# Two transformer blocks with convolution, attention, retention and gated feed-forward layers

A Trainium2 kernel in Tile, and a series of changes to it. Each change is traced through the code, then its result is given.

The kernel keeps most activations feature-major in 51 reusable SBUF units, which `take` and `give` hand out from a first-in, first-out list, and it uses eight PSUM banks through `Cycle` objects. The fp32 products of the projections and the feed-forward layers are split into high and low `F32R` parts and formed on TensorE by three matmuls, as in `mm3`; ScalarE and VectorE evacuate the banks, and DMAs move weights and spilled tensors. In `mixer1` the generator `fill` interleaves projection and convolution work with attention, and `Norm` gathers squares per half and spreads the reciprocal root over a bank by transposes. The feed-forward layer runs seven block products per job in `Quads` and then four accumulation stages in `Down`, passing its hidden tensor through the DRAM tile `hd`. Semaphores generated from the order of accesses to each tile order the engines, so a value is safe when its last reader is issued before the next writer of the same unit or bank.

## The inputs

The reference program's inputs, by name, type and shape:

~~~text
x: float32 [1, 1024, 1024]
p: float32 [1, 1, 1024, 256]
g_mix: float32 [1, 1024]
w_in: float32 [1, 1024, 3072]
conv_w: float32 [1, 3, 512]
conv_b: float32 [1, 512]
q_norm_g: float32 [1, 64]
k_norm_g: float32 [1, 64]
g_out_conv: float32 [1, 512]
g_out_attn: float32 [1, 512]
w_out: float32 [1, 1024, 1024]
g_ffn: float32 [1, 1024]
w_gate: float32 [1, 1024, 2816]
w_up: float32 [1, 1024, 2816]
ffn_conv_w: float32 [1, 3, 2816]
ffn_conv_b: float32 [1, 2816]
w_down: float32 [1, 2816, 1024]
g_ple: float32 [1, 1024]
w_ple_gate: float32 [1, 1024, 1024]
w_ple_proj: float32 [1, 256, 1024]
norm1_w_2: float32 [1, 1024]
w_in_2: float32 [1, 1024, 2852]
q_norm_w_2: float32 [1, 64]
k_norm_w_2: float32 [1, 64]
kv_norm_w_2: float32 [1, 128]
w_uk_2: float32 [1, 128, 64]
w_uv_2: float32 [1, 128, 64]
rel_bias_2: float32 [32, 8]
ret_gn_w_2: float32 [1, 512]
ret_gn_b_2: float32 [1, 512]
w_out_2: float32 [1, 1024, 1024]
norm2_w_2: float32 [1, 1024]
w_gate_2: float32 [1, 1024, 2816]
w_up_2: float32 [1, 1024, 2816]
w_down_2: float32 [1, 2816, 1024]
~~~

## The kernel

This version passes the check below. Parts that the changes do not touch are left out, as marked.

~~~python
from contextlib import ExitStack
import concourse.bass as bass
from concourse import mybir
F32 = mybir.dt.float32
F32R = mybir.dt.float32r
I32 = mybir.dt.int32
BF16 = mybir.dt.bfloat16
AF = mybir.ActivationFunctionType
OP = mybir.AluOpType
AX = mybir.AxisListType
PSUM = bass.MemoryType.PSUM
DRAM = bass.MemoryType.DRAM
T = 1024
D = 1024
NK = 8
FF = 2816
NFF = 22
HALF = (slice(0, 512), slice(512, 1024))
BIG = 1.0e30
class Cycle:
    def __init__(self, items):
        self.items, self.n = items, 0
# ... lines 23 to 25 left out
class Ctx:
    def __init__(self, tc, ctx, n_units):
        self.tc, self.nc = tc, tc.nc
        self.sb = ctx.enter_context(tc.tile_pool(name="sb", bufs=1))
        self.small = ctx.enter_context(tc.tile_pool(name="small", bufs=4))
        self.ps = ctx.enter_context(tc.tile_pool(name="ps", bufs=1, space=PSUM))
        self.dr = ctx.enter_context(tc.tile_pool(name="dr", bufs=1, space=DRAM))
# ... lines 33 to 38 left out
        self.bank = [self.ps.tile([128, 512], F32, name=f"m{i}") for i in range(8)]
        self.ring = Cycle(self.bank)
    def take(self):
        u = self.free_units.pop(0)
        self.n_taken = getattr(self, "n_taken", 0) + 1
        t = u.tile([128, 1024], F32, name=f"t{self.n_taken}")
        self.taken[id(t)] = (u, t)
        return t
    def take_last(self):
        self.free_units.insert(0, self.free_units.pop())
        return self.take()
    def takes(self, n):
        return [self.take() for _ in range(n)]
    def give(self, *us):
        for u in us:
            if isinstance(u, (list, tuple)):
                self.give(*u)
            else:
                self.free_units.append(self.taken.pop(id(u))[0])
    def slot(self):
        i = self.wn
        self.wn += 1
        return self.wraw[i % 2], self.whi[i % 4], self.wlo[i % 4]
    def load(self, src, cols=1024):
        s = self.slot()
        self.nc.sync.dma_start(s[0][:, :cols], src)
        return s
    def weights(self, src, cols=1024, eng=None):
        raw, hi, lo = self.early.pop(0) if self.early else self.load(src, cols)
        self.split(raw[:, :cols], hi[:, :cols], lo[:, :cols], eng)
        return hi.bitcast(F32R), lo.bitcast(F32R)
    def split(self, x, hi, lo, eng=None):
        self.nc.scalar.activation(hi.bitcast(F32R), x, AF.Copy)
        (eng or self.nc.vector).tensor_tensor(lo.bitcast(F32R), x, hi, OP.subtract)
def mm3(nc, out, w, a, first, last, skip=False):
    nc.tensor.matmul(out, w[0], a[0], start=first, stop=False, skip_group_check=skip)
    nc.tensor.matmul(out, w[0], a[1], start=False, stop=False, skip_group_check=skip)
    nc.tensor.matmul(out, w[1], a[0], start=False, stop=last, skip_group_check=skip)
def rsqrt(c, ss, n, scale, eps):
    nc = c.nc
    r = c.small.tile([128, 32], F32, name="rq")
# ... lines 80 to 82 left out
class Norm:
    def __init__(self, c, nfeat, gain, eps):
        self.c, self.nfeat, self.gain, self.eps = c, nfeat, gain, eps
        self.acc = None
        self.seen = [False, False]
    def add(self, x, h, tmp=None):
        c, s = self.c, HALF[h]
        if not self.seen[h]:
            self.seen[h] = True
            self.acc = c.take() if self.acc is None else self.acc
            c.nc.scalar.activation(self.acc[:, s], x[:, s], AF.Square)
            return
        t = c.take() if tmp is None else tmp
        c.nc.scalar.activation(t[:, s], x[:, s], AF.Square)
        c.nc.vector.tensor_tensor(self.acc[:, s], self.acc[:, s], t[:, s], OP.add)
        if tmp is None:
            c.give(t)
    def rstd(self, hs, ring):
        c = self.c
        nc = c.nc
        p, b = ring(), ring()
        n = 4 * len(hs)
        for j in range(n):
            o = hs[j // 4] * 512 + j % 4 * 128
            nc.tensor.matmul(p[:, j:j + 1], self.acc[:, o:o + 128], c.ones, start=True, stop=True)
        r = rsqrt(c, p[:, 0:n], n, 1.0 / self.nfeat, self.eps)
        for j in range(n):
            nc.tensor.transpose((b, p)[j // 4][:, j % 4 * 128:j % 4 * 128 + 128],
                                r[:, j:j + 1].to_broadcast([128, 128]), c.ident)
        return (b, p)[:len(hs)]
# ... lines 113 to 116 left out
    def one(self, x, k, hi, lo, h, rb, eng):
        c, s = self.c, HALF[h]
        t = c.take()
        c.nc.vector.scalar_tensor_tensor(t[:, s], x[:, s], self.gain[:, k:k + 1], rb, OP.mult, OP.mult)
        c.split(t[:, s], hi[:, s], lo[:, s], eng)
        c.give(t)
    def apply(self, xs, his, los, h, ring, rb=None):
        c = self.c
        rb = self.rstd((h,), ring)[0] if rb is None else rb
        for k, x in enumerate(xs):
            self.one(x, k, his[k], los[k], h, rb, c.nc.gpsimd if k % 2 else c.nc.vector)
        if h == 1:
            c.give(self.acc)
def pairs(his, los):
    return [(a.bitcast(F32R), b.bitcast(F32R)) for a, b in zip(his, los)]
def cols(p, s):
    return (p[0][:, s], p[1][:, s])
def conv_taps(nc, dst, src, w0, w1, s=slice(0, T)):
    for w, d in ((w1, 1), (w0, 2)):
        o = slice(max(s.start, d), s.stop)
# ... lines 137 to 145 left out
    def w(u, half):
        nc.sync.dma_start(c.pw[u][0].rearrange("p (k e) -> p k e", k=2)[:, :, half], src[u][:, :, half])
# ... lines 148 to 156 left out
def ple_proj(c, a, ring):
# ... lines 158 to 173 left out
    c.pp = c.dr.tile([8, 128, 1024], F32, name="pp")
# ... lines 175 to 191 left out
def head_rms(c, b, n, scale, bias):
# ... lines 193 to 195 left out
    r = c.small.tile([128, 16], F32, name="hr", bufs=2)
    nc.vector.tensor_reduce(r[:, 0:n], t[:, :n * 64].rearrange("p (g d) -> p g d", d=64), AX.X, OP.add)
    c.give(t)
    return rsqrt(c, r[:, 0:n], n, scale, bias)
def token_major(c, src, acts, ring, evac, n=256, eng=None):
    nc = c.nc
    w = [c.weights(src[i], cols=4 * n, eng=eng) for i in range(2)]
    for q in range(4):
        b = ring()
        for t in range(2):
            tok = slice((q * 2 + t) * 128, (q * 2 + t + 1) * 128)
            out = b[:, t * n:(t + 1) * n]
            for k in range(NK):
                wk = cols(w[k // 4], slice((k % 4) * n, (k % 4 + 1) * n))
                ah, al = cols(acts[k], tok)
                nc.tensor.matmul(out, ah, wk[0], start=k == 0, stop=False)
                nc.tensor.matmul(out, ah, wk[1], start=False, stop=False)
                nc.tensor.matmul(out, al, wk[0], start=False, stop=k == NK - 1)
            if t:
                evac(b, q)
            yield
def qkv_group(c, a, g, acts, ring):
    nc = c.nc
    def units(dst):
        if 2 * g not in dst:
            dst[2 * g], dst[2 * g + 1] = c.takes(2)
        return dst[2 * g], dst[2 * g + 1]
    def put(dst, scale, eps):
        def evac(b, q):
            us = units(dst)
            r = head_rms(c, b, 8, scale, eps).rearrange("p (t x h) -> p t x h", x=2, h=2)
            for x in range(2):
                o = us[x][:, q * 256:(q + 1) * 256].rearrange("p (t h d) -> p t h d", t=2, h=2)
                i = b.rearrange("p (t x h d) -> p t x h d", t=2, x=2, h=2)[:, :, x]
                nc.vector.tensor_tensor(o, i, r[:, :, x, :].unsqueeze(3).to_broadcast([128, 2, 2, 64]), OP.mult)
        return evac
    def put_v():
        def evac(b, q):
            us = units(c.v)
            for x in range(2):
                nc.scalar.activation(us[x][:, q * 256:(q + 1) * 256].rearrange("p (t e) -> p t e", t=2),
                                     b.rearrange("p (t x e) -> p t x e", t=2, x=2)[:, :, x], AF.Copy)
        return evac
    k, q, v = (token_major(c, a["w_qkv"][i], acts, ring, f) for i, f in (
        (2 + g, put(c.k, 1.0 / 64, 1e-6)), (g, put(c.q, 1.0, 64e-6)), (4 + g, put_v())))
    yield from chain((k, 4), (q, 4), (k, 4), (q, 4), (v, 8))
def conv_branch(c, a, acts, ring, norm):
    nc = c.nc
    cw, cb = c.vec["conv_w"], c.vec["conv_b"]
    for j in range(4):
        zc, u = c.takes(2)
        for part in (1, 2, 0):
            w = c.weights(a["w_conv"][part, j])
            for h in range(2):
                b, s = ring(), HALF[h]
                for k in range(NK):
                    mm3(nc, b, cols(w, slice(k * 128, k * 128 + 128)), cols(acts[k], s), k == 0, k == NK - 1)
                if part == 1:
                    nc.scalar.activation(zc[:, s], b, AF.Copy)
                elif part == 2:
                    nc.vector.tensor_tensor(u[:, s], b, zc[:, s], OP.mult)
                    nc.scalar.activation(zc[:, s], u[:, s], AF.Identity, bias=cb[:, j:j + 1],
                                         scale=cw[:, 8 + j:9 + j])
                    conv_taps(nc, zc, u, cw[:, j:j + 1], cw[:, 4 + j:5 + j], s)
                else:
                    nc.vector.tensor_tensor(zc[:, s], b, zc[:, s], OP.mult)
                    norm.add(zc, h, u)
                    nc.gpsimd.dma_start(c.yc[j][:, s], zc[:, s])
                    if h:
                        c.give(zc, u)
                yield
ROWS = (slice(0, 64), slice(64, 128))
def pack_pair(c, src, hp, gain, hi, lo, ring, both=()):
    nc = c.nc
    for h in range(2):
        b, s = ring(), HALF[h]
        for t in range(4):
            o = (4 * h + t) * 128
            nc.tensor.transpose(b[:, t * 128:(t + 1) * 128], src[hp][:, o:o + 128], c.ident)
        for e, r in enumerate(ROWS):
            nc.scalar.activation(hi[e][r, s].bitcast(F32R), b[r], AF.Copy, scale=gain[r])
            nc.vector.scalar_tensor_tensor(lo[e][0][lo[e][1], s].bitcast(F32R), b[r], gain[r], hi[e][r, s],
                                           OP.mult, OP.subtract)
            if both:
                nc.vector.tensor_copy(hi[e][ROWS[1 - e], s].bitcast(F32R), hi[e][r, s])
        if h:
            c.give(src[hp])
        yield
def pack_q(c, hp, gain, q, ring):
    return pack_pair(c, c.q, hp, gain, q, [(q[e], ROWS[1 - e]) for e in range(2)], ring)
class Attention:
    def __init__(self, c):
        self.c = c
        self.s, self.tr, self.out = Cycle(c.bank[2:5]), Cycle(c.bank[5:7]), Cycle(c.bank[7:8])
        self.st = {}
        self.first = Cycle(c.bank[5:8])
    def logits(self, hp, qi):
        c, nc = self.c, self.c.nc
        n = 128 * (qi + 1)
        q, k, kl = self.operands(hp)
# ... lines 296 to 298 left out
        for e, r in enumerate(self.low_rows):
            p, j = ps[e], (2 * hp + e) * 8 + qi
            bias = self.bias(2 * hp + e, qi, n)
            least, r2 = BIG * 10, c.small.tile([128, 2], F32, name="ar", bufs=8)
            for c0 in range(0, n, 512):
                m = min(512, n - c0)
                ch, b = slice(c0, c0 + max(256, m)), self.s()
                nc.tensor.matmul(b[:, :max(256, m)], q[e][:, t], k[e][:, ch], start=True, stop=False)
                nc.tensor.matmul(b[:, :max(256, m)], q[e][r, t], kl[r, ch], start=False, stop=True)
                lo = r2[:, c0 // 512:c0 // 512 + 1]
                nc.vector.tensor_tensor_reduce(p[:, c0:c0 + m], b[:, :m], bias[:, c0:c0 + m], 1.0, least,
# ... lines 310 to 313 left out
    def values(self, hp, qi):
# ... lines 315 to 319 left out
        for e in range(2):
            for g in range(0, qi + 1, 4):
# ... lines 322 to 326 left out
                d = ps[e][:, g * 128:(g + m) * 128]
                if g == 0 and qi % 2:
                    nc.vector.tensor_copy(d, tb[:, :m * 128])
                else:
                    nc.scalar.activation(d, tb[:, :m * 128], AF.Copy)
        for kb in range(qi + 1):
            for e, r in enumerate(ROWS):
                nc.tensor.matmul(o[r], self.v(2 * hp + e, kb), ps[e][:, kb * 128:(kb + 1) * 128],
                                 start=kb == 0, stop=kb == qi)
        c.give(ps)
        if qi % 4 == 3:
            rd = c.small.tile([128, 8], F32, name="rd", bufs=2).rearrange("p (e q) -> p e q", e=2)
# ... lines 339 to 341 left out
            for j in range(4):
                for e, r in enumerate(ROWS):
                    nc.tensor.matmul(rb[r, j * 128:(j + 1) * 128], rd[:, e, j:j + 1].to_broadcast([128, 64]),
                                     c.ident, start=True, stop=True)
# ... lines 346 to 363 left out
class Attention1(Attention):
# ... lines 365 to 371 left out
    def pack(self, hp):
        c = self.c
        k, kl = c.takes(2), c.take()
        yield from pack_pair(c, c.k, hp, c.vec["k_norm_g"], k, [(kl, r) for r in ROWS], self.first if hp == 0 else self.ring, both=True)
        q = c.takes(2)
        self.packs[hp] = q, k, kl
        yield from pack_q(c, hp, c.qg, q, self.first if hp == 0 else self.ring)
    def operands(self, hp):
        return self.packs[hp]
# ... lines 381 to 394 left out
    def finish(self, hp, half, o, rb):
        c, s = self.c, HALF[half]
        if half == 0:
            c.ya[hp] = c.take()
        y = c.ya[hp][:, s]
        c.nc.scalar.activation(y, rb, AF.Copy)
        c.nc.vector.tensor_tensor(y, o, y, OP.mult)
        if self.late is None:
            self.norm.add(c.ya[hp], half)
        else:
            self.late.append((c.ya[hp], half))
        if half:
            c.give(*self.packs[hp], c.v[hp])
def mixer1(c, a, h, xs, proj, norm_x):
    acts = pairs(*h)
    ring = Cycle(c.bank[0:2])
    tabs = c.takes(2)
    c.tab = Cycle(tabs)
    c.q, c.k, c.v, c.ya = {}, {}, {}, {}
    c.yc = [c.dr.tile([128, 1024], F32, name=f"yc{j}") for j in range(4)]
    def fill():
        yield from first
        norm_c = Norm(c, 512, c.vec["g_out_conv"], 1e-6)
        cv = conv_branch(c, a, acts, ring, norm_c)
        g1 = qkv_group(c, a, 1, acts, ring)
        for g, n in ((cv, 12), (g1, 24), (cv, 12)):
            for _ in range(n):
                next(g)
                yield
        next(cv, None)
        c.give(*h)
        yield from out_conv(c, a, ring, xs, norm_c, at)
        while len(c.ya) < 4:
            yield
        ya.extend(c.ya[i] for i in range(4))
        hi.extend(c.takes(4))
        lo.extend(c.takes(4))
        at.norm.apply(ya, hi, lo, 0, ring)
        yield
        yield from out_part(c, a["w_out"][1], pairs(hi, lo), ring, xs, (0,), norm, ws=ws, store=c.xf)
        rb.extend(norm.rstd((0,), ring))
    norm, ws = Norm(c, D, c.vec["g_ffn"], 1e-6), {}
    ya, hi, lo, rb = [], [], [], []
    first = qkv_group(c, a, 0, acts, ring)
    for i in range(17):
        next(first)
        if i in (1, 3):
            next(norm_x)
        if i >= 1:
            next(proj, None)
    filler = fill()
    at = Attention1(c, a, ring)
    for _ in at.pack(0):
        next(filler)
    at.run(filler, (2.08, 2.2, 2.5, 2.68))
    c.give(tabs)
    for _ in filler:
        pass
    ops = Operands(c, 4)
    at.norm.apply(ya, hi, lo, 1, Cycle(c.bank[2:4]))
    c.give(ya)
    ops.first(norm, xs, rb[0])
    quads = Quads(c, ops, hidden_pairs(a["w_gate"], a["w_up"]))
    for _ in out_part(c, a["w_out"][1], pairs(hi, lo), c.ring, xs, (1,), norm, ws=ws, store=c.xf):
        pass
    c.give(hi, lo)
    return quads, norm.last
def out_conv(c, a, ring, xs, n, at):
    nc = c.nc
    hi, lo = [], []
    rb = n.rstd((0, 1), ring)
    c.give(n.acc)
    for j in range(4):
        yc, p, l = c.takes(3)
        hi.append(p)
        lo.append(l)
        nc.sync.dma_start(yc, c.yc[j])
        for h in range(2):
            n.one(yc, j, p, l, h, rb[h], nc.gpsimd if h else nc.vector)
        c.give(yc)
        if j % 2:
            yield
    at.sums()
    yield from out_part(c, a["w_out"][0], pairs(hi, lo), ring, xs, (0, 1), load=a["xT"])
    c.give(hi, lo)
def out_part(c, src, acts, ring, xs, halves, norm=None, load=None, ks=range(4), ws=None, store=None):
    nc = c.nc
    n = len(ks)
    for u in range(4):
        if ws is None:
            w = c.weights(src[u][:, ks[0] * 256:(ks[0] + n) * 256], cols=n * 256)
        else:
            if u not in ws:
                ws[u] = c.weights(src[u])
            w = cols(ws[u], slice(ks[0] * 256, (ks[0] + n) * 256))
        for m in range(2):
            if load is not None:
                xs.append(c.take())
                nc.sync.dma_start(xs[-1], load[2 * u + m])
            for h in halves:
                b, s = ring(), HALF[h]
                for i in range(n):
                    mm3(nc, b, cols(w, slice(i * 256 + m * 128, i * 256 + m * 128 + 128)), cols(acts[ks[i]], s),
                        i == 0, i == n - 1)
                x = xs[2 * u + m]
                nc.vector.tensor_tensor(x[:, s], b, x[:, s], OP.add)
                if store is not None:
                    nc.sync.dma_start(store[2 * u + m][:, s], x[:, s])
                if norm is not None:
                    norm.add(x, h)
                yield
ORDER = (1, 2, 6, 7, 5, 4, 3)
LO, HI = slice(0, 512), slice(512, 1024)
class Operands:
# ... lines 509 to 511 left out
    def put(self, p, j, x, eng=None):
        t = self.u[p][j] = self.c.take()
        self.c.split(x, t[:, LO], t[:, HI], eng)
    def parts(self, p, j):
        t = self.u[p][j]
        return t[:, LO].bitcast(F32R), t[:, HI].bitcast(F32R)
    def scaled(self, out, x, k, rb):
        self.c.nc.vector.scalar_tensor_tensor(out, x, self.gain[:, k:k + 1], rb, OP.mult, OP.mult)
    def first(self, norm, xs, rb):
        c = self.c
        self.gain, self.xs = norm.gain, xs
        self.t = c.takes(self.n)
        for j, t in enumerate(self.t):
            for k, p, s in ((j, 1, LO), (j + self.n, 2, HI)):
                self.scaled(t[:, s], xs[k][:, LO], k, rb)
                self.put(p, j, t[:, s], c.nc.gpsimd)
    def second(self, rb, then):
        c = self.c
        tt = c.nc.vector.tensor_tensor
        self.t2 = c.takes(self.n)
        for j, v in enumerate(self.t2):
            for k, s in ((j, LO), (j + self.n, HI)):
                self.scaled(v[:, s], self.xs[k][:, HI], k, rb)
                c.give(self.xs[k])
            then(j)
        for j, (t, v) in enumerate(zip(self.t, self.t2)):
            tt(t[:, LO], v[:, LO], t[:, LO], OP.subtract)
            d = c.take()
            tt(d[:, LO], v[:, HI], t[:, LO], OP.subtract)
            tt(t[:, HI], t[:, HI], d[:, LO], OP.subtract)
            self.put(6, j, d[:, LO])
            c.give(d)
    def rest(self, p):
        c = self.c
        for j, (t, v) in enumerate(zip(self.t, self.t2)):
            if p == 7:
                c.nc.vector.tensor_tensor(v[:, LO], v[:, HI], v[:, LO], OP.subtract)
# ... lines 549 to 555 left out
class Quads:
    GROUP = 4
    def __init__(self, c, acts, srcs):
        self.c, self.acts, self.srcs = c, acts, srcs
        self.ring = [t for p in zip(c.whi, c.wlo) for t in p]
        c.give(c.wraw)
        g = range(self.GROUP)
        self.steps = [(n, p) for ps in ((1, 2), (6,)) for n in g for p in ps]
        self.steps += [(n, p) for i in g[::2] for p in (7, 5, 4, 3) for n in (i, i + 1)]
        self.steps += [(n, p) for n in range(self.GROUP, len(srcs)) for p in ORDER]
        self.raw, self.s, self.ops, self.done = {}, {}, [], 0
        for n in g:
            self.load(n, 0, c.take())
    def load(self, n, i, t):
        self.raw.setdefault(n, []).append(t)
        self.c.nc.sync.dma_start(t, self.srcs[n][i])
    def loads(self, n):
        if n < len(self.srcs):
            for i in range(2):
                self.load(n, i, self.c.take())
    def prep(self, upto):
        while self.done < min(len(self.steps), upto):
            n, p = self.steps[self.done]
            if (n, p) == (3, 3):
                self.loads(self.GROUP)
            elif p == 1 and n >= self.GROUP:
                self.loads(n + 1)
            u = self.ring[self.done % 8]
            self.c.split(self.operand(n, p), u[:, LO], u[:, HI])
            if p == 3:
                self.c.give(self.raw.pop(n), self.s.pop(n))
            self.ops.append(u)
            self.done += 1
    def run(self, jobs, rstd, last):
        c, g = self.c, self.GROUP
        self.prep(2 * g)
        late, banks = {2 * g + 1: 7, 3 * g: 5, 3 * g + 2: 4, 3 * g + 4: 3}, {}
        for i, (n, p) in enumerate(self.steps):
            if i == 2 * g:
                self.acts.second(rstd(Cycle([banks[0][1], banks[1][1]])),
                                 lambda j: self.load(j, 1, c.take_last()))
            if i >= 2 * g:
                self.prep(i + 8)
            if i in late:
                self.acts.rest(late[i])
            if n not in banks:
                banks[n] = c.ring(), c.ring()
            bank = banks[n][0 if p in (1, 6, 5, 3) else 1]
            self.product(p, bank, self.ops.pop(0))
            if n == len(jobs) - 1:
                c.give(self.acts.u.pop(p))
                last(p, self)
            jobs[n](p, bank)
    def operand(self, n, p):
        c, (w0, *rest) = self.c, self.raw[n]
        w1 = rest[0] if rest else None
# ... lines 612 to 630 left out
    def product(self, p, bank, u):
        n = self.acts.n
        for j in range(n):
            w = tuple(u[:, o + j * 128:o + j * 128 + 128].bitcast(F32R) for o in (0, 512))
            mm3(self.c.nc, bank, w, self.acts.parts(p, j), p in (1, 2, 7) and j == 0, j == n - 1,
                skip=p not in (1, 2, 7))
def hidden_pairs(w_gate, w_up):
    return [(w[2 * i], w[2 * i + 1]) for i in range(NFF // 2) for w in (w_gate, w_up)]
def ffn(c, quads, rstd, w_down, xd, norm, conv=None, out=None):
    nc = c.nc
    tt = nc.vector.tensor_tensor
    hd = c.dr.tile([11, 128, 3584], F32, name="hd" + ("2" if out is not None else ""))
    def collect(t, p, bank):
        if p == 1:
            t.append(c.take())
            nc.scalar.activation(t[0][:, LO], bank, AF.Copy)
        elif p == 2:
            tt(t[0][:, LO], bank, t[0][:, LO], OP.add)
        elif p == 6:
            t.append(c.take())
            nc.scalar.activation(t[1][:, LO], bank, AF.Copy)
        elif p == 7:
            nc.scalar.activation(t[1][:, HI], bank, AF.Copy)
        elif p == 5:
            tt(t[1][:, HI], bank, t[1][:, HI], OP.add)
        elif p == 4:
            tt(t[1][:, LO], bank, t[1][:, LO], OP.add)
    def gate(i, g, cc):
        def evac(p, bank):
            collect(g, p, bank)
            if conv:
                if p == 3:
                    nc.scalar.activation(g[0][:, HI], bank, AF.Copy)
                if p in (4, 3):
# ... lines 665 to 672 left out
                    c.give(g[e])
                    cc[e] = y
            else:
                if p == 2:
                    nc.scalar.activation(g[0][:, LO], g[0][:, LO], AF.Silu)
                    cc[0] = g[0]
                elif p == 4:
                    nc.scalar.activation(g[1], g[1], AF.Silu)
                    cc[1] = g[1]
                elif p == 3:
                    nc.scalar.activation(g[0][:, HI], bank, AF.Silu)
        return evac
    def up(i, u, cc):
        first = []
        def evac(p, bank):
            collect(u, p, bank)
            if 0 in cc and p in (2, 4, 3) and not first:
                first.append(p)
                tt(u[0][:, LO], u[0][:, LO], cc[0][:, LO], OP.mult)
                nc.sync.dma_start(hd[i][:, 0:512], u[0][:, LO])
            if p == 4:
                tt(u[1], u[1], cc[1], OP.mult)
                nc.sync.dma_start(hd[i][:, 512:1024], u[1][:, LO])
                nc.sync.dma_start(hd[i][:, 3072:3584], u[1][:, HI])
                c.give(cc[1])
            elif p == 3:
                tt(u[0][:, HI], bank, cc[0][:, HI], OP.mult)
                c.give(cc[0])
                d, e = c.takes(2)
                tt(e[:, LO], u[0][:, HI], u[0][:, LO], OP.subtract)
                tt(d[:, LO], u[1][:, HI], e[:, LO], OP.subtract)
                tt(d[:, HI], u[1][:, HI], u[0][:, HI], OP.subtract)
                nc.sync.dma_start(hd[i][:, 1024:2048], d)
                tt(e[:, HI], u[1][:, LO], d[:, LO], OP.subtract)
                nc.sync.dma_start(hd[i][:, 2048:3072], e)
                c.give(d, e, u)
        return evac
    jobs = []
    for i in range(11):
        cc = {}
        jobs += gate(i, [], cc), up(i, [], cc)
    second = Down(c, hd, w_down, xd, norm, out)
    quads.run(jobs, rstd, second.ahead)
    return second.run()
class Down:
    N = 11
    def __init__(self, c, hd, w_down, xd, norm, out):
        self.c, self.hd, self.w, self.xd, self.norm, self.out = c, hd, w_down, xd, norm, out
        self.a, self.b = c.bank[0:4], c.bank[4:8]
        self.seq = [(s, j) for s in range(len(STAGES)) for j in range(self.N)]
        self.xs, self.s4, self.kept, self.x, self.v, self.loaded = {}, [], {}, {}, {}, 0
    def dma(self, t, src):
        self.c.nc.sync.dma_start(t, src)
        return t
    def ahead(self, p, quads):
        c = self.c
        if p == 1:
            self.ring_x = Cycle(c.takes(6))
            self.load(2)
        elif p == 6:
            self.load(3)
            o = quads.done % 8
            self.ring = Cycle(c.takes(4) + quads.ring[o:] + quads.ring[:o])
    def load(self, upto):
        c = self.c
        while self.loaded < min(upto, len(self.seq)):
            stage, j = self.seq[self.loaded]
            need = 2 if stage in (1, 2) else 1
            if len(self.x) + len(self.v) + need > len(self.ring_x.items):
                return
            self.loaded += 1
            o = sum(len(s) for s in STAGES[:stage]) * 512
            width = 512 * len(STAGES[stage])
            if stage == 0:
                self.kept[j] = self.dma(c.take(), self.w[j][0])
            elif stage < 3:
                self.v[stage, j] = self.dma(self.ring_x(), self.w[j][1])
            x = self.ring_x()
            self.dma(x[:, :width], self.hd[j][:, o:o + width])
            self.x[stage, j] = x[:, :width]
    def parts(self, x):
        h, l = self.ring(), self.ring()
        n = x.shape[1]
        self.c.split(x, h[:, :n], l[:, :n])
        return h, l
    def operands(self, stage, j):
# ... lines 759 to 761 left out
        if stage == 0:
            return self.parts(self.kept[j]), self.parts(x)
        if stage == 1:
            if j % 2 == 0:
                self.s4.append(c.take())
            u, w = self.kept.pop(j), c.take()
            tt(w[:, LO], v[:, LO], v[:, HI], OP.add)
            tt(w[:, LO], w[:, LO], u[:, LO], OP.subtract)
            tt(w[:, HI], u[:, LO], v[:, LO], OP.subtract)
            tt(self.s4[j // 2][:, HALF[j % 2]], u[:, HI], w[:, LO], OP.subtract)
            r = self.parts(w), self.parts(x)
            c.give(w)
            if j < 4:
                self.xs[2 * j + 1] = self.dma(u, self.xd[2 * j + 1])
            else:
                c.give(u)
            return r
        if stage == 2:
            tt(v[:, LO], v[:, LO], v[:, HI], OP.add)
            return self.parts(v), self.parts(x)
        return self.parts(self.s4[j // 2][:, HALF[j % 2]]), self.parts(x)
    def product(self, j, i, m, p, ops):
        w, x = ops
        bank = (self.b if p in (2, 7, 4) else self.a)[m]
        lo = slice(i * 512 + m * 128, i * 512 + m * 128 + 128)
        mm3(self.c.nc, bank, [t[:, lo].bitcast(F32R) for t in w], [t[:, HALF[i]].bitcast(F32R) for t in x],
            p in (1, 2, 7) and j == 0, j == self.N - 1, skip=p not in (1, 2, 7))
    def add(self, t, h, bank, done=True):
        nc, x = self.c.nc, self.xs[t][:, HALF[h]]
        nc.vector.tensor_tensor(x, bank, x, OP.add)
        if done:
            if self.norm is not None:
                self.norm.add(self.xs[t], h)
            else:
                nc.sync.dma_start(self.out[t][:, HALF[h]], x)
    def sums(self, stage):
        if stage == 0:
            order = [(2 * m, 0, self.a[m], False) for m in range(4)] + [(2 * m, 0, self.b[m], True) for m in range(4)]
        elif stage == 1:
            order = [(2 * m + 1, h, b[m], False) for h, b in ((0, self.a), (1, self.b)) for m in range(4)]
        else:
            order = [(2 * m + 1, h, b[m], True) for h, b in ((1, self.a), (0, self.b)) for m in range(4)]
        for o in order:
            self.add(*o)
    def run(self):
        c, n = self.c, self.N
        extra = self.ring.items[:4]
        for stage, ps in enumerate(STAGES):
            tail = []
            for j in range(n):
                at = stage * n + j
                self.load(at + 6)
                ops = self.operands(stage, j)
                if stage == 3 and j >= n - 3:
                    tail.append((j, ops))
                    continue
                for i, p in enumerate(ps):
                    for m in range(4):
                        self.product(j, i, m, p, ops)
                if stage == 0 and j in (4, 5, 6, 7):
                    t = 2 * (j - 4)
                    self.xs[t] = c.take()
                    self.dma(self.xs[t][:, LO], self.xd[t][:, LO])
                elif stage == 2 and j in (4, 5, 6, 7):
                    t = 2 * (j - 4)
                    self.dma(self.xs[t][:, HI], self.xd[t][:, HI])
                elif stage == 3 and j == 3 and self.norm is not None:
                    xl = [self.xs[m] for m in range(8)]
                    nh, nl = c.takes(8), c.takes(8)
                    self.norm.apply(xl, nh, nl, 0, Cycle(self.b))
            if stage < 3:
                self.sums(stage)
            else:
                for m in range(4):
                    for j, ops in tail:
                        self.product(j, 0, m, 3, ops)
                    self.add(2 * m, 1, self.a[m])
        c.give(extra, self.s4, self.ring_x.items)
        c.wraw = c.takes(2)
        if self.norm is None:
            return None
        return xl, (nh, nl), lambda: self.norm.apply(xl, nh, nl, 1, Cycle(self.b))
STAGES = ((1, 2), (6, 7), (5, 4), (3,))
def ple(c, a, xs, h, norm, second):
    nc = c.nc
    acts = pairs(*h)
    for hh in range(2):
        s = HALF[hh]
        for m in range(8):
            if (hh, m) == (0, 2):
                second()
            w = c.weights(a["w_ple_gate"][m])
            pp, sg = c.takes(2)
            nc.sync.dma_start(pp[:, s], c.pp[m][:, s])
# ... lines 856 to 863 left out
            norm.add(xs[m], hh)
        norm.apply(xs, *h, hh, c.ring)
    return h
def block1(c, a):
    proj = ple_proj(c, a, Cycle(c.bank[2:5]))
    h = []
    norm = norm_in(c, h, c.x0, c.vec["g_mix"], proj)
    next(norm)
    xs = []
    quads, rstd = mixer1(c, a, h, xs, proj, norm)
    xs, h, second = ffn(c, quads, rstd, a["w_down"], c.xf, Norm(c, D, c.vec["g_ple"], 1e-6),
                conv=(c.vec["ffn_conv_w"], c.vec["ffn_conv_b"]))
    h = ple(c, a, xs, h, Norm(c, D, c.vec["norm1_w_2"], 1e-6), second)
    c.give(xs)
    return h
def norm_in(c, h, xs, gain, filler):
    n = Norm(c, D, gain, 1e-6)
    for k in range(8):
        n.add(xs[k], 0)
        if k % 2:
            next(filler, None)
    rb, = n.rstd((0,), Cycle(c.bank[6:8]))
    next(filler, None)
    his, los = c.takes(8), c.takes(8)
    h += his, los
    n.apply(xs, his, los, 0, c.ring, rb)
    yield
    for k in range(8):
        n.add(xs[k], 1)
    ring = Cycle([c.bank[6], c.bank[5]])
    rb, = n.rstd((1,), ring)
    yield
    n.apply(xs, his, los, 1, ring, rb)
    c.give(xs)
    yield
class TopK:
    BY_DVE, BY_ACT = (7, 4, 2), (6, 5, 3)
    NONE = -3.0e38
# ... lines 902 to 1017 left out
class Latent:
# ... lines 1019 to 1023 left out
    def product(self, a, acts, ring):
        c, nc = self.c, self.c.nc
        w = [c.weights(a["w2_latent"][i, :, :(3, 3, 2)[i] * 292], cols=(3, 3, 2)[i] * 292) for i in range(3)]
        for t in range(8):
            b = ring()[:, 0:292]
            tok = slice(t * 128, t * 128 + 128)
            for k in range(NK):
                wk = cols(w[k // 3], slice((k % 3) * 292, (k % 3 + 1) * 292))
                ah, al = cols(acts[k], tok)
                nc.tensor.matmul(b, ah, wk[0], start=k == 0, stop=False)
                nc.tensor.matmul(b, ah, wk[1], start=False, stop=False)
                nc.tensor.matmul(b, al, wk[0], start=False, stop=k == NK - 1)
            nc.scalar.activation(self.ck[:, tok], b[:, 0:128], AF.Copy)
            nc.vector.tensor_copy(self.iq[:, tok], b[:, 128:256])
            nc.vector.tensor_copy(self.ikw[:, t], b[:, 256:292])
            yield
    def index(self, ring):
# ... lines 1041 to 1071 left out
        iw = c.small.tile([128, 32], F32, name="iw", bufs=1)
# ... lines 1073 to 1078 left out
    def keys(self, a, ring):
# ... lines 1080 to 1083 left out
        ss = c.small.tile([128, 8], F32, name="css", bufs=1)
# ... lines 1085 to 1098 left out
        for h in range(2):
# ... lines 1100 to 1109 left out
            ss = c.small.tile([128, 4], F32, name="kss", bufs=2)
# ... lines 1111 to 1128 left out
class Retention:
    def __init__(self, c, a, g):
        self.c, self.a, self.g = c, a, g
        self.qkv = c.dr.tile([8, 128, 768], F32, name=f"qkv{g}")
    def put(self, i, t0, src):
        dst = self.qkv[t0:t0 + 2, :, 256 * i:256 * i + 256].rearrange("t p e -> p t e")
        self.c.nc.sync.dma_start(dst, src.rearrange("p (t e) -> p t e", t=2))
# ... lines 1136 to 1138 left out
        def evac(b, q):
            t0 = 2 * q
            u = c.take()
            d = u[:, 0:512].rearrange(heads, t=2, h=4)
            e = u[:, 512:1024].rearrange(heads, t=2, h=4)
            b4 = b.rearrange(heads, t=2, h=4)
            cs = c.rope[:, t0 * 64:t0 * 64 + 128].rearrange("p (t d) -> p t d", t=2)
            sn = c.rope[:, 512 + t0 * 64:512 + t0 * 64 + 128].rearrange("p (t d) -> p t d", t=2)
            nc.vector.tensor_tensor(d, b4, cs.unsqueeze(2).to_broadcast([128, 2, 4, 64]), OP.mult)
            for o, j in ((slice(0, 32), slice(32, 64)), (slice(32, 64), slice(0, 32))):
                nc.vector.tensor_tensor(e[:, :, :, o], b4[:, :, :, j],
                                        sn[:, :, o].unsqueeze(2).to_broadcast([128, 2, 4, 32]), OP.mult)
            nc.gpsimd.tensor_tensor(u[:, 0:512], u[:, 0:512], u[:, 512:1024], OP.add)
            self.put(i, t0, u[:, 0:512])
            c.give(u)
# ... lines 1154 to 1163 left out
    def run(self, ring, yd):
# ... lines 1165 to 1201 left out
        for t in range(8):
# ... lines 1203 to 1232 left out
            sm = c.small.tile([128, 16], F32, name="gn")
# ... lines 1234 to 1274 left out
    def operands(self, hp):
        return self.packs[hp], (self.lat.kh, self.lat.kh), self.lat.kl
# ... lines 1277 to 1285 left out
    def v(self, head, kb):
        return self.lat.v[:, kb * 64:kb * 64 + 64]
# ... lines 1288 to 1299 left out
def t5_tables(c, a, ring):
# ... lines 1301 to 1310 left out
    d = c.dr.tile([8, 384], F32, name="t5d")
# ... lines 1312 to 1317 left out
    c.t5d = c.dr.tile([2, 128, 1024], F32, name="t5")
# ... lines 1319 to 1340 left out
def block2(c, a, h, out):
# ... lines 1342 to 1348 left out
    gd = c.dr.tile([128, 1024], F32, name="gd")
    yd = [c.dr.tile([128, 1024], F32, name=f"yd{j}") for j in range(4)]
# ... lines 1351 to 1354 left out
        def evac(b, q):
            if 2 * g not in c.q:
                c.q[2 * g], c.q[2 * g + 1] = c.takes(2)
            r = head_rms(c, b, 8, 1.0, 64e-6).rearrange("p (t x h) -> p t x h", x=2, h=2)
            for x in range(2):
                o = c.q[2 * g + x][:, q * 256:(q + 1) * 256].rearrange("p (t h d) -> p t h d", t=2, h=2)
                i = b.rearrange("p (t x h d) -> p t x h d", t=2, x=2, h=2)[:, :, x]
                nc.vector.tensor_tensor(o, i, r[:, :, x, :].unsqueeze(3).to_broadcast([128, 2, 2, 64]), OP.mult)
# ... lines 1363 to 1445 left out
VECS = [("g_mix", 8), ("conv_w", 12), ("conv_b", 4), ("q_norm_g", 1), ("k_norm_g", 1), ("g_out_conv", 4),
# ... lines 1447 to 1449 left out
def setup(c, a):
    nc = c.nc
    c.ident = c.sb.tile([128, 128], F32, name="ident")
    nc.sync.dma_start(c.ident, a["ident"])
    c.den = c.sb.tile([128, 64], F32, name="den")
    c.state = c.sb.tile([128, 2, 64], F32, name="state")
    c.yss = c.sb.tile([128, 64], F32, name="yss")
    nv = sum(n for _, n in VECS)
    vt = c.sb.tile([128, nv], F32, name="vecs")
# ... lines 1459 to 1463 left out
    c.mhalf = c.sb.tile([128, 16], F32, name="mhalf")
    nc.vector.memset(c.mhalf, -0.5)
    c.ones = c.sb.tile([128, 1], F32, name="ones")
    nc.vector.memset(c.ones, 1.0)
    c.qg = c.sb.tile([128, 1], F32, name="qg")
    nc.vector.tensor_scalar(c.qg, c.vec["q_norm_g"], -1.0, None, OP.mult)
    c.qg2 = c.sb.tile([128, 1], F32, name="qg2")
    nc.vector.tensor_scalar(c.qg2, c.vec["q_norm_w_2"], -1.0, None, OP.mult)
    c.gchunk = c.vec["gchunk"]
def body(tc, a, out):
    with ExitStack() as ctx:
        c = Ctx(tc, ctx, 51)
        ple_load(c, a)
        c.xd = [c.dr.tile([128, 1024], F32, name=f"xd{m}") for m in range(8)]
        c.xf = [c.dr.tile([128, 1024], F32, name=f"xf{m}") for m in range(8)]
        block2(c, a, block1(c, a), out)
def tiles_fm(w, width=128):
    import numpy as np
    K, M = w.shape
    return np.ascontiguousarray(w.reshape(K // 128, 128, M // width, width).transpose(2, 1, 0, 3)).reshape(
        M // width, 128, K // 128 * width)
def fcols(v, n=None):
    import numpy as np
    return np.ascontiguousarray(v.reshape(-1, 128).T)
def prep(i):
    import numpy as np
    i = {k: np.asarray(v) for k, v in i.items()}
    o = {}
    o["xT"] = np.ascontiguousarray(i["x"][0].T).reshape(8, 128, 1024)
    o["pT"] = np.ascontiguousarray(i["p"][0, 0].T).reshape(2, 128, 1024)
    o["w_ple_proj"] = tiles_fm(i["w_ple_proj"][0], 512)
    w = i["w_in"][0]
    o["w_conv"] = tiles_fm(w[:, :1536]).reshape(3, 4, 128, 1024)
    o["w_qkv"] = tok_units(w[:, 1536:], 256)
    o["w_out"] = np.stack([tiles_fm(i["w_out"][0][j * 512:(j + 1) * 512], 256) for j in range(2)])
    o["w_gate"], o["w_up"] = tiles_fm(i["w_gate"][0]), tiles_fm(i["w_up"][0])
    o["w_down"] = down_units(i["w_down"][0])
    o["w_ple_gate"] = tiles_fm(i["w_ple_gate"][0])
    o["ident"] = np.eye(128, dtype=np.float32)
    cw = i["conv_w"][0]
    v = {"g_mix": fcols(i["g_mix"][0]), "conv_w": np.concatenate([fcols(cw[j]) for j in range(3)], 1),
         "conv_b": fcols(i["conv_b"][0]), "q_norm_g": np.tile(i["q_norm_g"][0], 2)[:, None],
         "k_norm_g": np.tile(i["k_norm_g"][0], 2)[:, None], "g_out_conv": fcols(i["g_out_conv"][0]),
         "g_out_attn": fcols(i["g_out_attn"][0]), "g_ffn": fcols(i["g_ffn"][0]),
         "ffn_conv_w": np.concatenate([fcols(i["ffn_conv_w"][0][j]) for j in range(3)], 1),
         "ffn_conv_b": fcols(i["ffn_conv_b"][0]), "g_ple": fcols(i["g_ple"][0])}
    v.update({"norm1_w_2": fcols(i["norm1_w_2"][0]), "q_norm_w_2": np.tile(i["q_norm_w_2"][0], 2)[:, None],
              "k_norm_w_2": np.tile(i["k_norm_w_2"][0], 2)[:, None], "kv_norm_w_2": fcols(i["kv_norm_w_2"][0]),
              "ret_gn_w_2": fcols(i["ret_gn_w_2"][0]), "ret_gn_b_2": fcols(i["ret_gn_b_2"][0]),
              "norm2_w_2": fcols(i["norm2_w_2"][0])})
    w = i["w_in_2"][0]
    o["w2_latent"] = latent_units(w[:, 512:804])
    o["w2_tok"] = tok_units(np.concatenate([w[:, 0:512], w[:, 804:2340]], 1), 256)
    o["w2_gate"] = tiles_fm(w[:, 2340:])
    o["w_ukv_2"] = np.ascontiguousarray(np.concatenate([i["w_uk_2"][0], i["w_uv_2"][0]], 1))
    o["rel_bias_2"] = i["rel_bias_2"]
    o["t5_onehot"] = t5_onehot()
    o["flip"] = np.ascontiguousarray(np.eye(128, dtype=np.float32)[::-1])
    o["rope"], o["decay"], o["gtab"], v["gchunk"] = retention_tables()
    o["w_out_2"] = np.stack([tiles_fm(i["w_out_2"][0][j * 512:(j + 1) * 512], 256) for j in range(2)])
    o["w_gate_2"], o["w_up_2"] = tiles_fm(i["w_gate_2"][0]), tiles_fm(i["w_up_2"][0])
    o["w_down_2"] = down_units(i["w_down_2"][0])
    o["vecs"] = np.ascontiguousarray(np.concatenate([v[n] for n, _ in VECS], 1))
    o["alibi"] = alibi_table()
    return o
# ... lines 1529 to 1532 left out
def tok_units(w, n):
    import numpy as np
    M = w.shape[1]
# ... lines 1536 to 1563 left out
    def lay(x):
        return x.reshape(8, 128, 64).transpose(1, 0, 2).reshape(128, 512)
# ... lines 1566 to 1586 left out
def kernel(**inputs):
# ... lines 1588 to 1594 left out
    args = {n[3:-5]: nc.dram_tensor(n, v.shape, _mybir.dt.from_np(v.dtype), kind="ExternalInput").ap()
            for n, v in arrays.items()}
    out = nc.dram_tensor("out_0_dram", (8, 128, 1024), F32, kind="ExternalOutput").ap()
# ... lines 1598 to 1603 left out
~~~

## The check

Each version is built for the chip and then run in the instruction-level simulator with its race detector on. The run must end, and the outputs must be finite and agree with the reference within bounds. A version can fail by a data race (a PSUM bank conflict among them), a semaphore race, a deadlock, NaN or inf, wrong values, a read of memory that it has not written, or a refusal by the build. The simulator fills memory that was never written with NaN and refuses most reads of bytes that still belong to an earlier tile. Tile gives a tile its slot at its first write; tiles of one tag take their slots in the order in which the code first writes them, while other ready work may be reordered; a deadlock over slots is found when the kernel is built.

## Change 1, to the kernel above

~~~diff
--- before.py
+++ after.py
@@ -462,13 +462,18 @@
 def out_conv(c, a, ring, xs, n, at):
     nc = c.nc
     hi, lo = [], []
+    ys = c.takes(4)
+    for j, yc in enumerate(ys):
+        nc.sync.dma_start(yc, c.yc[j])
+        for h in range(2):
+            n.add(yc, h)
+    yield
     rb = n.rstd((0, 1), ring)
     c.give(n.acc)
-    for j in range(4):
-        yc, p, l = c.takes(3)
+    for j, yc in enumerate(ys):
+        p, l = c.takes(2)
         hi.append(p)
         lo.append(l)
-        nc.sync.dma_start(yc, c.yc[j])
         for h in range(2):
             n.one(yc, j, p, l, h, rb[h], nc.gpsimd if h else nc.vector)
         c.give(yc)
@@ -590,10 +595,11 @@
         c, g = self.c, self.GROUP
         self.prep(2 * g)
         late, banks = {2 * g + 1: 7, 3 * g: 5, 3 * g + 2: 4, 3 * g + 4: 3}, {}
+        for n in range(g):
+            banks[n] = c.ring(), c.ring()
         for i, (n, p) in enumerate(self.steps):
-            if i == 2 * g:
-                self.acts.second(rstd(Cycle([banks[0][1], banks[1][1]])),
-                                 lambda j: self.load(j, 1, c.take_last()))
+            if i == 2:
+                self.acts.second(rstd(Cycle(banks[g - 1])), lambda j: self.load(j, 1, c.take_last()))
             if i >= 2 * g:
                 self.prep(i + 8)
             if i in late:
~~~

The change makes `out_conv` load all four `c.yc` tiles first and call `n.add` on each half before `n.rstd`, and makes `Quads.run` reserve its first banks up front and call `acts.second` at step 2. Two things are to be checked: whether `n.acc` holds the square of each conv tile exactly once when `n.rstd` reads it, and whether `banks[g - 1]` carries no unread sum when `rstd` writes it.

`conv_branch` calls `norm.add(zc, h, u)` for 4 values of `j` and 2 halves, just before it stores the same data to `c.yc[j]`. `fill` advances `cv` through 12 + 12 of its 24 yields before `out_conv` starts, and passes `norm_c` on as `n`. Both entries of `self.seen` are then True, so each of the eight new `n.add(yc, h)` calls adds another square into `self.acc`.

With S the sum over the four tiles, `n.rstd((0, 1), ring)` therefore reads 2S. It still scales by `1.0 / self.nfeat` with 512 features, so `rb[h]` comes out smaller by a factor of √2, eps aside. `n.one` writes every conv tile at about 0.707 of its value, and `out_part` multiplies that by `a["w_out"][0]` and adds it to the residual.

At step 2 of `Quads.run`, job 3 has not begun; its first product is step 6. `out_part` has already read its sums out of all banks, so `banks[g - 1]` is free. The doubled squares alone make the conv share of the output wrong.

Verdict: it gives wrong values.

Result: the version gave wrong values.

~~~text
output 0 (1, 1024, 1024): relative error 4.783e-01 (under 2e-2 is asked for); farthest at (0, 0, 744): -48.13722610473633 for 61.92811965942383
~~~

## Change 2, to the kernel above

~~~diff
--- before.py
+++ after.py
@@ -451,9 +451,9 @@
     for _ in filler:
         pass
     ops = Operands(c, 4)
-    at.norm.apply(ya, hi, lo, 1, Cycle(c.bank[2:4]))
+    at.norm.apply(ya, hi, lo, 1, c.ring)
     c.give(ya)
-    ops.first(norm, xs, rb[0])
+    ops.first(norm, xs, norm.rstd((0,), c.ring)[0])
     quads = Quads(c, ops, hidden_pairs(a["w_gate"], a["w_up"]))
     for _ in out_part(c, a["w_out"][1], pairs(hi, lo), c.ring, xs, (1,), norm, ws=ws, store=c.xf):
         pass
~~~

The change gives the half-1 `at.norm.apply` banks from `c.ring` and has `ops.first` take a newly computed `norm.rstd((0,), c.ring)` in place of `rb[0]`. Two things are to be checked: whether the banks that `c.ring` hands out hold no value still to be read, and whether half 0 of `norm.acc` is complete and still held when the new `rstd` reads it.

`c.ring` is `Cycle(self.bank)` over all eight banks. When the changed lines are issued, `at.run` has returned and `for _ in filler: pass` has ended `fill`. `norm_x` has passed its third yield, after the last read of its scale, and `mixer1` and `block1` advance `proj` nowhere later. The scale that `fill` left in a bank of `ring` has lost its reader. Within the new code, the four `self.one` calls of `apply` are issued before the second `rstd`, and the eight `self.scaled` reads in `ops.first` before `out_part` draws a bank. Whichever banks are handed out, no value is overwritten ahead of its reader.

Half 0 of `norm.acc` receives eight `norm.add(x, h)` calls, for `u` 0 to 3 and `m` 0 to 1, from the `out_part` with halves `(0,)` inside `fill`. `apply` with `h == 1` gives back `at.norm.acc`, a different unit, while `norm.last` still needs `norm.acc`. `rstd((0,), ...)` reads columns 0 to 511, and the later `out_part` with `(1,)` writes only 512 to 1023. The sum is complete and held.

Verdict: it passes the check.

Result: the version passed the check.

## Change 3, on top of change 2

This one passes the check and is taken as given; some later changes start from it.

~~~diff
--- before.py
+++ after.py
@@ -432,9 +432,8 @@
         at.norm.apply(ya, hi, lo, 0, ring)
         yield
         yield from out_part(c, a["w_out"][1], pairs(hi, lo), ring, xs, (0,), norm, ws=ws, store=c.xf)
-        rb.extend(norm.rstd((0,), ring))
     norm, ws = Norm(c, D, c.vec["g_ffn"], 1e-6), {}
-    ya, hi, lo, rb = [], [], [], []
+    ya, hi, lo = [], [], []
     first = qkv_group(c, a, 0, acts, ring)
     for i in range(17):
         next(first)
~~~

## Change 4, on top of change 3

~~~diff
--- before.py
+++ after.py
@@ -450,9 +450,10 @@
     for _ in filler:
         pass
     ops = Operands(c, 4)
-    at.norm.apply(ya, hi, lo, 1, c.ring)
+    two = Cycle(c.bank[2:4])
+    at.norm.apply(ya, hi, lo, 1, two)
     c.give(ya)
-    ops.first(norm, xs, norm.rstd((0,), c.ring)[0])
+    ops.first(norm, xs, norm.rstd((0,), two)[0])
     quads = Quads(c, ops, hidden_pairs(a["w_gate"], a["w_up"]))
     for _ in out_part(c, a["w_out"][1], pairs(hi, lo), c.ring, xs, (1,), norm, ws=ws, store=c.xf):
         pass
~~~

The change draws the banks for the half-1 `at.norm.apply` and for the following `norm.rstd((0,), ...)` from one cycle, `two`, over `c.bank[2:4]`. Two things are to be checked: whether every read of the first scale in `c.bank[3]` precedes the second call's transposes into it, and whether `ops.first` reads the second scale before `out_part` reuses that bank through `c.ring`.

`two` holds two banks and each `rstd` draws two, so both calls use `p = c.bank[2]` and `b = c.bank[3]`; with one half, `(b, p)[:len(hs)]` returns bank 3. `apply` issues four `self.one` calls over `ya`, each with one `scalar_tensor_tensor` reading that bank, before it returns. The second `rstd` is traced after that. Its column matmuls into bank 2 follow the first `rsqrt` read, and its four transposes into bank 3 follow the four reads. Each later write waits for those reads, so the first scale lives long enough.

`ops.first` runs 4 values of `j` times 2 entries, so eight `self.scaled` reads of bank 3; `put` then splits the SBUF result. `Quads(...)` starts only weight loads. `out_part` with `(1,)` follows, and 4 values of `u` times 2 of `m` draw eight banks from the eight in `c.ring`, bank 3 among them. The matmul with `start` set that overwrites bank 3 is issued after all eight reads and waits for them. The second scale is consumed first.

Verdict: it passes the check.

Result: the version passed the check.

## Change 5, on top of change 3

~~~diff
--- before.py
+++ after.py
@@ -450,9 +450,10 @@
     for _ in filler:
         pass
     ops = Operands(c, 4)
-    at.norm.apply(ya, hi, lo, 1, c.ring)
+    two = Cycle(c.bank[2:4])
+    at.norm.apply(ya, hi, lo, 1, two)
     c.give(ya)
-    ops.first(norm, xs, norm.rstd((0,), c.ring)[0])
+    ops.first(norm, xs, norm.rstd((0,), two)[0])
     quads = Quads(c, ops, hidden_pairs(a["w_gate"], a["w_up"]))
     for _ in out_part(c, a["w_out"][1], pairs(hi, lo), c.ring, xs, (1,), norm, ws=ws, store=c.xf):
         pass
@@ -589,10 +590,11 @@
         c, g = self.c, self.GROUP
         self.prep(2 * g)
         late, banks = {2 * g + 1: 7, 3 * g: 5, 3 * g + 2: 4, 3 * g + 4: 3}, {}
+        for n in range(g):
+            banks[n] = c.ring(), c.ring()
         for i, (n, p) in enumerate(self.steps):
-            if i == 2 * g:
-                self.acts.second(rstd(Cycle([banks[0][1], banks[1][1]])),
-                                 lambda j: self.load(j, 1, c.take_last()))
+            if i == 2:
+                self.acts.second(rstd(Cycle(banks[g - 1])), lambda j: self.load(j, 1, c.take_last()))
             if i >= 2 * g:
                 self.prep(i + 8)
             if i in late:
@@ -778,7 +780,10 @@
         if stage == 2:
             tt(v[:, LO], v[:, LO], v[:, HI], OP.add)
             return self.parts(v), self.parts(x)
-        return self.parts(self.s4[j // 2][:, HALF[j % 2]]), self.parts(x)
+        r = self.parts(self.s4[j // 2][:, HALF[j % 2]]), self.parts(x)
+        if j % 2 or j == self.N - 1:
+            c.give(self.s4[j // 2])
+        return r
     def product(self, j, i, m, p, ops):
         w, x = ops
         bank = (self.b if p in (2, 7, 4) else self.a)[m]
@@ -825,6 +830,7 @@
                     t = 2 * (j - 4)
                     self.dma(self.xs[t][:, HI], self.xd[t][:, HI])
                 elif stage == 3 and j == 3 and self.norm is not None:
+                    c.wraw = c.takes(2)
                     xl = [self.xs[m] for m in range(8)]
                     nh, nl = c.takes(8), c.takes(8)
                     self.norm.apply(xl, nh, nl, 0, Cycle(self.b))
@@ -835,8 +841,7 @@
                     for j, ops in tail:
                         self.product(j, 0, m, 3, ops)
                     self.add(2 * m, 1, self.a[m])
-        c.give(extra, self.s4, self.ring_x.items)
-        c.wraw = c.takes(2)
+        c.give(extra, self.ring_x.items)
         if self.norm is None:
             return None
         return xl, (nh, nl), lambda: self.norm.apply(xl, nh, nl, 1, Cycle(self.b))
~~~

The change runs both late norms of `mixer1` on `c.bank[2:4]`, reserves the first banks in `Quads.run` and calls `acts.second` at step 2, and in `Down` frees `s4` units and takes `c.wraw` during stage 3. Two things are to be checked: whether `banks[g - 1]` is free until `acts.second` has read its scale, and whether each `s4` unit is given only after its last reader is issued.

`self.steps` begins (0,1), (0,2), (1,1), (1,2), and job 3 first appears at steps 6 and 7. `acts.second` runs at step 2: `rstd` writes `banks[3]` for it first, and it issues its eight `self.scaled` reads before it returns. Between steps 2 and 6 the evacuations read only the banks of jobs 1 and 2. `out_part` had read out all its sums earlier. At steps 6 and 7 `mm3` starts with `start` True, and the Trainium skill's PSUM page says such a matmul overwrites. The scale is read in time and leaves no residue. Only job 0 has taken its `p == 1` unit by step 2, against four jobs at step 8, so `second` starts with three more units free than before, and the other jobs take those three afterwards. In `mixer1`, `two` reuses banks 2 and 3 only after the four `one` reads, and `out_part` draws bank 3 from `c.ring` after the eight reads of `ops.first`.

Stage 3 reads `self.s4[j // 2]` at an even `j` and the next odd one, through `self.parts`, which copies it into ring units; the products read only those copies. The gives fall at `j` 1, 3, 5, 7, 9 and 10, one for each of six units, and the final `c.give` no longer names `s4`. At `j == 3` two units are back, which covers `c.wraw = c.takes(2)`. Each give follows the last reader.

Verdict: it passes the check.

Result: the version passed the check.

## Change 6, on top of change 3

~~~diff
--- before.py
+++ after.py
@@ -685,7 +685,7 @@
         first = []
         def evac(p, bank):
             collect(u, p, bank)
-            if 0 in cc and p in (2, 4, 3) and not first:
+            if 0 in cc and p in (2, 4) and not first:
                 first.append(p)
                 tt(u[0][:, LO], u[0][:, LO], cc[0][:, LO], OP.mult)
                 nc.sync.dma_start(hd[i][:, 0:512], u[0][:, LO])
~~~

The change drops step 3 from the steps at which `up` may multiply `u[0][:, LO]` by `cc[0][:, LO]` and store it to `hd[i][:, 0:512]`. Two things are to be checked: whether `cc` holds key 0 by step 2 or 4 of every `up` job, with and without `conv`, and whether the differences formed at step 3 read an already multiplied `u[0][:, LO]`.

`block1` passes `conv`, so `gate` sets `cc[e]` only under `if p in (4, 3)`. `g[0][:, HI]` is written only at step 3, and `up` reads `cc[1]` at its own step 4, so `gate` sets `cc[1]` at 4 and `cc[0]` at 3. For jobs 0 and 1, `self.steps` runs (0,4), (1,4), (0,3), (1,3). At (1,2) and (1,4) `cc` therefore lacks key 0; at (1,3) the key is present, but 3 is no longer in the tuple. Jobs 2 and 3 follow the same order. Without `conv`, `gate` sets `cc[0]` at step 2, before `up` reaches its own.

So `hd[0][:, 0:512]` and `hd[1][:, 0:512]` are never stored. Stage 0 of `Down.load` reads `self.hd[j][:, o:o + width]` with offset 0 and width 1024: for `j` 0, half of the 128 by 1024 block is unwritten DRAM, which the simulator fills with NaN.

The differences at (1,3) also use an unmultiplied `u[0][:, LO]`. Those values are finite and would show only in the final comparison, so the unwritten half is met first.

Verdict: it produces NaN or inf.

Result: the version produced NaN or inf.

~~~text
NonfiniteError: hd_4704 has 65536 nan elements, 50%
~~~

## Change 7, to the kernel above

~~~diff
--- before.py
+++ after.py
@@ -590,10 +590,11 @@
         c, g = self.c, self.GROUP
         self.prep(2 * g)
         late, banks = {2 * g + 1: 7, 3 * g: 5, 3 * g + 2: 4, 3 * g + 4: 3}, {}
+        for n in range(g):
+            banks[n] = c.ring(), c.ring()
         for i, (n, p) in enumerate(self.steps):
-            if i == 2 * g:
-                self.acts.second(rstd(Cycle([banks[0][1], banks[1][1]])),
-                                 lambda j: self.load(j, 1, c.take_last()))
+            if i == 2:
+                self.acts.second(rstd(Cycle(banks[g - 1])), lambda j: self.load(j, 1, c.take_last()))
             if i >= 2 * g:
                 self.prep(i + 8)
             if i in late:
~~~

The change makes `Quads.run` take the banks of the first four jobs before its loop and call `acts.second` at step 2, with its scale in `banks[g - 1]`. Two things are to be checked: whether the scale in `banks[g - 1]` is read before job 3's products overwrite it, and whether enough units are free at step 2 for `acts.second` and its `take_last` loads.

With `g` equal to 4, the loop before the steps draws eight banks in the order in which jobs 0 to 3 drew them. Step 2 is (1,1); job 3 first multiplies at step 6, (3,1), and step 7, (3,2). `rstd` writes the scale into `banks[3]`, and `acts.second` issues eight `self.scaled` reads of it within step 2. Steps 2 to 5 touch only `banks[1]` and `banks[2]`. Step 6 and step 7 begin with `start` True, which by the Trainium skill's PSUM page overwrites instead of adding. The scale is read first and does not leak into the products.

At step 8 of the kernel, four `p == 1` evacuations had each taken a unit; at step 2 only job 0 has, so three more are free. `second` takes 4 for `t2`, then for each `j` gives two `xs` units and `take_last` takes one, then `put(6, ...)` keeps 4 with one `d` in passing. Its lowest point is 5 below its start and its end is 4 below. Steps 2, 4 and 6 then take the other three. The free count never falls below the kernel's lowest.

Verdict: it passes the check.

Result: the version passed the check.

## Change 8, on top of change 7

~~~diff
--- before.py
+++ after.py
@@ -451,9 +451,10 @@
     for _ in filler:
         pass
     ops = Operands(c, 4)
-    at.norm.apply(ya, hi, lo, 1, Cycle(c.bank[2:4]))
+    two = Cycle(c.bank[2:4])
+    at.norm.apply(ya, hi, lo, 1, two)
     c.give(ya)
-    ops.first(norm, xs, rb[0])
+    ops.first(norm, xs, norm.rstd((0,), two)[0])
     quads = Quads(c, ops, hidden_pairs(a["w_gate"], a["w_up"]))
     for _ in out_part(c, a["w_out"][1], pairs(hi, lo), c.ring, xs, (1,), norm, ws=ws, store=c.xf):
         pass
@@ -780,7 +781,10 @@
         if stage == 2:
             tt(v[:, LO], v[:, LO], v[:, HI], OP.add)
             return self.parts(v), self.parts(x)
-        return self.parts(self.s4[j // 2][:, HALF[j % 2]]), self.parts(x)
+        r = self.parts(self.s4[j // 2][:, HALF[j % 2]]), self.parts(x)
+        if j % 2 or j == self.N - 1:
+            c.give(self.s4[j // 2])
+        return r
     def product(self, j, i, m, p, ops):
         w, x = ops
         bank = (self.b if p in (2, 7, 4) else self.a)[m]
@@ -827,6 +831,7 @@
                     t = 2 * (j - 4)
                     self.dma(self.xs[t][:, HI], self.xd[t][:, HI])
                 elif stage == 3 and j == 3 and self.norm is not None:
+                    c.wraw = c.takes(2)
                     xl = [self.xs[m] for m in range(8)]
                     nh, nl = c.takes(8), c.takes(8)
                     self.norm.apply(xl, nh, nl, 0, Cycle(self.b))
@@ -837,8 +842,7 @@
                     for j, ops in tail:
                         self.product(j, 0, m, 3, ops)
                     self.add(2 * m, 1, self.a[m])
-        c.give(extra, self.s4, self.ring_x.items)
-        c.wraw = c.takes(2)
+        c.give(extra, self.ring_x.items)
         if self.norm is None:
             return None
         return xl, (nh, nl), lambda: self.norm.apply(xl, nh, nl, 1, Cycle(self.b))
~~~

The change computes the half-0 scale for `ops.first` anew on the `c.bank[2:4]` cycle shared with `at.norm.apply`, gives `s4` units back during stage 3 of `Down`, and takes `c.wraw` at its step 3. Two things are to be checked: whether enough units are free there for `c.wraw`, `nh` and `nl`, and whether `c.bank[3]` keeps each scale until its last read.

By step 3 of stage 3, `operands` has run for `j` 0 to 3 and has given `self.s4[0]` at `j` 1 and `self.s4[1]` at `j` 3. Each give follows `self.parts`, whose split is the last read of that unit. `c.wraw = c.takes(2)` takes two units, so `nh, nl = c.takes(8), c.takes(8)` finds the count that the version it starts from had, as does the single unit that `one` borrows. The other `s4` units come back at `j` 5, 7, 9 and 10, and the closing `c.give(extra, self.ring_x.items)` gives none of them twice. The units suffice.

`two` yields banks 2 and 3 to each `rstd`, and both scales land in `c.bank[3]`. The four `one` reads over `ya` are issued before the second call's transposes, which wait for them. `ops.first` then issues eight `scaled` reads of the second scale, which comes from columns of `norm.acc` completed in `fill`, before `out_part` draws that bank from `c.ring`. The call left in `fill` writes the two banks of `ring`, 0 and 1, and only reads `acc`. Both scales stay until their last read.

Verdict: it passes the check.

Result: the version passed the check.
